# A change to a kernel

A Trainium2 kernel in raw Bass. Each change is traced through the code before it is run; then its result is given, and at the end why.

## The inputs

From the reference program:

~~~python
D_MODEL = 1024
BATCH = 1
SEQ = 256
DEPTH = 2
N_MEM = 256
HEAD_DIM = 64
SWA_HEADS = 8
SWA_KV_HEADS = 2
SWA_GROUP = SWA_HEADS // SWA_KV_HEADS
WINDOW = 128
SB_HEADS = 8
SB_BLOCK = 128
HGRN_HEAD_DIM = 128
HGRN_HEADS = D_MODEL // HGRN_HEAD_DIM
HGRN_CHUNK = 32
XA_HEADS = 4
XA_HEAD_DIM = D_MODEL // XA_HEADS
D_FF = 128 * ((8 * D_MODEL // 3 + 127) // 128)
CONV_WIDTH = 3
ROPE_THETA = 10000.0
EPS = 1e-6
N_EVEN = (DEPTH + 1) // 2
N_ODD = DEPTH // 2
SWA_Q_W = SWA_HEADS * HEAD_DIM
SWA_KV_W = SWA_KV_HEADS * HEAD_DIM
SB_W = SB_HEADS * HEAD_DIM
AB_IN = SWA_Q_W + 2 * SWA_KV_W + 3 * SB_W
AB_OUT = SWA_Q_W + SB_W
N_MIXERS = 2
POOL_WINDOWS = (2, 4, 8, 16)
POOL_GROUPS = len(POOL_WINDOWS)
POOL_GROUP_DIM = D_MODEL // POOL_GROUPS
N_HEADS = 16
N_KV_GROUPS = 4
HEADS_PER_GROUP = N_HEADS // N_KV_GROUPS
HEAD_DIM_2 = D_MODEL // N_HEADS
Q_DIM = N_HEADS * HEAD_DIM_2
KV_DIM = N_KV_GROUPS * HEAD_DIM_2
N_BRANCHES = 3
CMP_STRIDE = 16
CMP_BLOCK = 2 * CMP_STRIDE
def setup_inputs(seed=0):
    out = dict(first_inputs(seed))
    for name, value in second_inputs(seed + 1).items():
        if name != "x":
            out[name + "_2"] = value
    return out
def setup_inputs(seed=0):
    import zlib
    import numpy as np
    out = dict(_drawn_inputs(seed))
    spreads = {}
    factors = {'norm_cross': 8.0,
     'norm_mem': 5.31,
     'swa_q_norm': 5.954,
     'swa_k_norm': 7.579,
     'hgrn_o_norm': 3.441,
     'xa_q_norm': 8.0,
     'xa_k_norm': 7.681,
     'nsa_pe_k_2': 23.017,
     'nsa_pe_v_2': 3.737,
     'swa_sinks': 8.0}
    for name, (base, spread) in spreads.items():
        noise = np.random.default_rng([zlib.crc32(name.encode()), seed]).standard_normal(out[name].shape)
        drawn = base * np.exp(spread * noise) if base else spread * noise
        out[name] = __import__('jax').numpy.asarray(drawn.astype(out[name].dtype))
    for name, factor in factors.items():
        out[name] = (out[name] * factor).astype(out[name].dtype)
    return out
~~~

## The kernel

This version passes the check below. Parts that the changes do not touch are left out, as marked.

~~~python
from contextlib import ExitStack
import concourse.bass as bass
import numpy as np
from concourse import mybir
F32 = mybir.dt.float32
F32R = mybir.dt.float32r
I32 = mybir.dt.int32
U32 = mybir.dt.uint32
ALU = mybir.AluOpType
ACT = mybir.ActivationFunctionType
AX = mybir.AxisListType.X
P = 128
T = 256
D = 1024
NB = D // P
BLK = T
# ... lines 17 to 24 left out
HALF = MOE_FF // 2
ALPHA = 4.0 ** 0.25
NCMP = 15
# ... lines 28 to 36 left out
        self.name, self.kind, self.n, self.g, self.e, self.a = name, kind, n, g, e, a
# ... lines 38 to 51 left out
    for name, kind, n in order:
# ... lines 53 to 61 left out
PHASES, PER_EXPERT, SLOTS = plan()
ARENA = 53184
FIRST = SLOTS - 8 * PER_EXPERT
AHEAD = 3
STREAM = SLOTS + DEPTH
CONST = {}
# ... lines 68 to 84 left out
def build(nc, stream, x_in, mem_in, pos_in, params, consts, stage_consts, w1_in, out):
    ctx = ExitStack()
    with ctx:
        used = [(nc.sbuf_base + 31) // 32 * 32]
        placed = {}
        ctx.enter_context(nc.sbuf_tensor("arena", [P, ARENA], F32))
        def sb(name, cols, dt=F32):
            at = used[0]
# ... lines 93 to 96 left out
        def over(name, first, cols, dt=F32, skip=0):
            return nc.alloc_sbuf_tensor_at(name, [P, cols], dt, offset=placed[first] + skip * 4)
        def sem(name):
            return ctx.enter_context(nc.semaphore(name))
# ... lines 101 to 109 left out
        rstd = sb("rstd", BLK)
        const = sb("const", N_CONST)
        par = sb("par", N_PARAM)
        stage = sb("stage", 1024)
        zero = sb("zero", P, F32R)
        small = sb("small", 640)
# ... lines 116 to 124 left out
        rope_tmp = over("rope_tmp", "alo", 4 * BLK)
        ps = ctx.enter_context(nc.psum_tensor("ps", [P, 8, 512], F32))
        assert used[0] <= nc.sbuf_base, (used[0], nc.sbuf_base)
        def C(name, a=0, n=None):
            at, size = CONST[name]
            return const[:, at + a:at + (size if n is None else a + n)]
        def R(name, a=0, n=1):
            return par[:, PARAM[name][0] + a:PARAM[name][0] + a + n]
        def W(block, n=1):
            return work[:, block * BLK:(block + n) * BLK]
        def Wc(col, n):
            return work[:, col:col + n]
        def xb(b, n=1):
            return x[:, b * BLK:(b + n) * BLK]
        def banks(b, n=2):
            return ps[:, b:b + n, :].rearrange("p b c -> p (b c)")
        def r3(ap, b):
            return ap.rearrange("p (b c) -> p b c", b=b)
# ... lines 143 to 146 left out
        banks_drained = sem("banks_drained")
# ... lines 148 to 179 left out
        rope_rot = sem("rope_rot")
        heads_ready = sem("heads_ready")
        dup_ready = sem("dup_ready")
        dup_copied = sem("dup_copied")
        v_turned = sem("v_turned")
        v_copied = sem("v_copied")
        scores_ready = sem("scores_ready")
        mask_rounded = sem("mask_rounded")
# ... lines 188 to 193 left out
        o_drained = sem("o_drained")
# ... lines 195 to 222 left out
        gates_ready = sem("gates_ready")
        cmp_dup = sem("cmp_dup")
        cmp_cols = sem("cmp_cols")
        cmp_hidden = sem("cmp_hidden")
        cmp_bias = sem("cmp_bias")
        cmp_silu = sem("cmp_silu")
        cmp_kv = sem("cmp_kv")
        cmp_kv_copied = sem("cmp_kv_copied")
        cmp_rot = sem("cmp_rot")
        cmp_roped = sem("cmp_roped")
        cmp_scores = sem("cmp_scores")
        cmp_shifted = sem("cmp_shifted")
        cmp_exp = sem("cmp_exp")
# ... lines 236 to 241 stand in the diff
        top2_diff = sem("top2_diff")
        top2_exp = sem("top2_exp")
        cw_diag = sem("cw_diag")
        cw_ps = sem("cw_ps")
# ... lines 246 to 263 left out
        block = ctx.enter_context(nc.Block())
# ... lines 265 to 268 left out
        FEW_TAKE = 24 * BLK
        FEW_WEIGHT = Wc(32 * BLK, 2048)
# ... lines 271 to 273 left out
        FEW_GATE = 48 * BLK
        SWA_U, XA_U, NSA_U = 0, (4, 6), 8
        SWA_O, SB_O, XA_O, NSA_O = 0, 4, (8, 10), 12
        PROBS = [Wc(10752, 1024), Wc(11776, 1024), hf[:, 0:1024]]
# ... lines 278 to 288 stand in the diff
        SCORE_BANK = (0, 6)
        ident = ident_r[:, :].bitcast(F32)
        halves = lambda t, half: t.rearrange("p (n t) -> p n t", t=2 * half)
        hg_tiles = lambda t: t.rearrange("p (h n t) -> p h n t", h=8, n=2)
        HG_A = W(40, 12).rearrange("p (h n t) -> p h n t", h=8, n=3)
        SB_T = [Wc(4608 + 1024 * i, 1024) for i in range(2)]
# ... lines 295 to 298 left out
        def units(kind):
# ... lines 300 to 303 left out
            return [(0, qt, 0) for qt in range(2)]
# ... lines 305 to 307 left out
            return 4 * (1 - o % 2) if kind == "xa" else 4 + o % 2
        def hi_at(g, odd=0):
            return (g + odd * PER_EXPERT) % DEPTH
        def at_least(eng, s, value):
# ... lines 312 to 317 stand in the diff
            with eng.Fori(0, EXPERTS // 2) as pair:
                for odd in range(2):
                    body(pair * 2 + odd, odd)
        def wait_lo(eng, g, e=0):
# ... lines 322 to 326 left out
        def _(sp):
# ... lines 328 to 330 left out
            sp.dma_start(Wc(10752, 256).bitcast(I32), pos_in).then_inc(positions_loaded, 16)
# ... lines 332 to 349 left out
            sp.wait_ge(out_stored, 16 * QUARTERS)
        @block.gpsimd
        def _(pool):
            def split_lo(g, e=0, odd=0):
# ... lines 354 to 359 stand in the diff
                def expert(e, odd):
                    for g in range(FIRST + DEPTH, FIRST + DEPTH + PER_EXPERT):
                        split_lo(g, e, odd)
                expert_pairs(pool, expert)
        @block.scalar
        def _(act):
            chain = [0]
            def link(ins):
                chain[0] += 1
                ins.then_inc(act_step, 1)
                act.wait_ge(act_step, chain[0])
            def split_hi(g, e=0, odd=0):
# ... lines 372 to 374 left out
                nc.scalar.activation(whi[hi_at(g, odd)][:, :], raw[g % RAWS][:, :], ACT.Copy).then_inc(hi_ready, 1)
            def split_phase(name, then=None):
                ph = PHASES[name]
                for s in range(ph.n):
                    split_hi(ph.g + s + DEPTH)
                    if then is not None and s in then:
                        then[s]()
            def load_log_exp():
                act.preload_act_table_set("natural_log_exp_and_others")
            def norm_act(n, count, eps):
                act.wait_ge(sums_ready, n + 1)
                link(nc.scalar.activation(rstd[:, :], ps[:, 7, 0:BLK], ACT.Ln, scale=1.0 / count, bias=eps_ap(eps)))
                nc.scalar.activation(rstd[:, :], rstd[:, :], ACT.Exp, scale=-0.5).then_inc(rstd_ready, 1)
            def eps_ap(eps):
                return C("eps6") if eps == 1e-6 else C("eps5")
# ... lines 390 to 396 stand in the diff
                        u = u0 + step
                        act.wait_ge(negmax_ready, u + 1)
                        probs, s0, nk = PROBS[u % 3], STATS[u % 3], P * key_tiles(kind, us[step][1])
                        if kind == "swa":
                            nc.scalar.activation(small[:, s0 + 12:s0 + 16], small[:, s0 + 8:s0 + 12], ACT.Exp)
                        scores = banks(SCORE_BANK[u % 2])
# ... lines 403 to 407 left out
                    if step >= 2:
# ... lines 409 to 412 left out
                        nc.scalar.activation(r3(PT[u % 2], 4)[:, :, 0:nk], r3(banks(2), 4)[:, :, 0:nk], ACT.Copy).then_inc(pt_copied, 1)
                if kind != "swa":
                    load_log_exp()
            def ffn_act(layer, conv):
                for i in range(4):
# ... lines 418 to 421 left out
                    for s in range(ph.n):
                        if conv:
                            gate = Wc(512 * ((ph.g + s) % BANKS), BLK)
                            act.wait_ge(banks_drained, ph.e + s + 1)
                            nc.scalar.activation(gate, gate, ACT.Silu).then_inc(gate_act, 1)
# ... lines 427 to 431 left out
            def silu_gate(ph, s, e=0):
# ... lines 433 to 435 left out
                nc.scalar.activation(Wc(512 * bank, BLK), ps[:, bank, 0:BLK], ACT.Silu).then_inc(gate_act, 1)
# ... lines 437 to 497 left out
            def decay_factors(k):
                act.wait_ge(hg_d, k - 1)
                d = HG_D[k % 3]
                if HG_ROUNDS[k] == 0:
                    nc.scalar.activation(hg_tiles(d)[:, :, 0, :], hg_tiles(d)[:, :, 0, :], ACT.Exp)
                    nc.scalar.activation(hg_tiles(d)[:, :, 1, :], hg_tiles(W(8, 8))[:, :, 1, :], ACT.Exp).then_inc(hg_e, 1)
                else:
                    nc.scalar.activation(d, d, ACT.Exp).then_inc(hg_e, 1)
            for s in range(hg.n):
                if s >= 8:
                    act.wait_ge(slot_used, hg.g + s + 1)
                    act.wait_ge(banks_drained, hg.e + s)
                    nc.scalar.activation(HG_OUT[s], ps[:, (hg.g + s) % BANKS, :], ACT.Copy).then_inc(banks_drained, 1)
# ... lines 511 to 515 left out
                if s == 9:
                    act.wait_ge(hg_s, 3)
                    nc.scalar.activation(HG_A[:, :, 1, :], r3(banks(4), 8), ACT.Copy).then_inc(hg_a, 1)
                if 6 <= s <= 13 and s != 8:
                    decay_factors(s - 4 if s < 8 else s - 5)
                if 10 <= s <= 13:
                    j = s - 10
                    act.wait_ge(hg_turned, j + 1)
                    nc.scalar.activation(r3(hg_values[:, :], 2)[:, :, j * 256:(j + 1) * 256], r3(ps[:, 3, :], 2), ACT.Copy).then_inc(hg_kept, 1)
            act.wait_ge(banks_drained, hg.e + hg.n)
            nc.scalar.activation(W(24, 8), W(24, 8), ACT.Silu).then_inc(hg_gate, 1)
# ... lines 527 to 530 left out
            for c in range(QUARTERS):
                act.wait_ge(hg_osum, c + 1)
                chain[0] += 1
                nc.scalar.activation(W(8 + 2 * c, 2), ps[:, 4 + c, :], ACT.Ln, scale=1.0 / 128, bias=C("eps6")).then_inc(act_step, 1)
            for c in range(QUARTERS):
                act.wait_ge(act_step, chain[0] - 3 + c)
                nc.scalar.activation(W(8 + 2 * c, 2), W(8 + 2 * c, 2), ACT.Exp, scale=-0.5).then_inc(hg_orstd, 1)
            act.dma_start(stage[:, :], stage_consts[STAGE["pool"]]).then_inc(stage_loaded, 16)
# ... lines 539 to 541 left out
            split_phase("pool")
            norm_act(8, D, 1e-5)
            act.dma_start(stage[:, :], stage_consts[STAGE["nsa"]]).then_inc(stage_loaded, 16)
            act.dma_start(Wc(8192, 4480), w1_in).then_inc(w1_loaded, 16)
            ffn_act(2, False)
            norm_act(9, D, 1e-5)
# ... lines 548 to 562 stand in the diff
            act.wait_ge(top2_diff, 1)
            nc.scalar.activation(small[:, 504:506], small[:, 504:506], ACT.Exp).then_inc(top2_exp, 1)
            act.wait_ge(x_turned, 1)
            nc.scalar.activation(FEW_TOK, banks(3, 4), ACT.Copy).then_inc(x_tokens, 1)
            def few_keep_hi(e, j):
                act.wait_ge(few_turned, e * (2 * HALF) + (j + 1))
                nc.scalar.activation(few_act(ahi, j % HALF), ps[:, 7, 0:P], ACT.Copy).then_inc(few_act_hi, 1)
            def few_keep_y(e):
                act.wait_ge(slot_used, e * PER_EXPERT + (FIRST + PER_EXPERT))
                at_least(act, spread_out, e * 2)
                nc.scalar.activation(FEW_Y, banks(3), ACT.Copy).then_inc(y_kept, 1)
            def few_expert(e):
                for part in range(2):
                    gu, down = PHASES[f"moe_gu{part}"], PHASES[f"moe_down{part}"]
                    for s in range(gu.n):
# ... lines 578 to 582 left out
                        nc.scalar.activation(Wc(FEW_GATE + P * bank, P), ps[:, bank, 0:P], ACT.Silu).then_inc(gate_act, 1)
# ... lines 584 to 590 left out
            with act.If(few_flag(act)):
                for n, (col, bank, width) in enumerate(((0, 3, 2), (1024, 2, 1), (1536, 7, 1))):
                    act.wait_ge(spread_ps, n + 1)
                    nc.scalar.activation(Wc(FEW_GIVE + col, 512 * width), banks(bank, width), ACT.Copy).then_inc(spread_ready, 1)
# ... lines 595 to 610 left out
        def _(pe):
# ... lines 612 to 616 left out
            def keep_warm(bank, n):
                for _ in range(n):
                    mm(ps[:, bank, 0:BLK], zero[:, :], zero[:, :].unsqueeze(1).to_broadcast([P, 2, P]), start=True, stop=True)
# ... lines 620 to 637 left out
            def proj_pe(name, h, then=None, idle=0, norm=None):
                ph = PHASES[name]
                for s in range(ph.n):
                    proj_slot(ph, s, h=h, idle=0 if s else idle, norm=None if s else norm)
                    if then is not None and s in then:
                        then[s]()
# ... lines 644 to 687 left out
            def turn(dst, src):
                return nc.tensor.transpose(dst, src, ident)
            def softmax_pe(kind, u0, o0, q_at, k_at, v_at, cmp=None):
                us = units(kind)
                branches = 2 if kind == "nsa" else 1
                for step in range(len(us) + 3):
                    if step < len(us):
                        u = u0 + step
                        g, qt, br = us[step]
# ... lines 697 to 709 left out
                        for h in range(4):
                            at = place(kind, h)
                            for last_c, (q, kk) in zip((False, True) if kind == "xa" else (True,), zip(q_at(g, h, qt), k_at(g, h, br))):
                                last = mm(ps[:, bank + at // 2, (at % 2) * 256:(at % 2) * 256 + nk], q, kk[:, 0:nk],
                                          start=kind == "xa" and not last_c, stop=last_c, skip_group_check=True)
                        last.then_inc(scores_ready, 1)
                    if 2 <= step <= len(us) + 1:
# ... lines 717 to 722 stand in the diff
                            for kt in range(key_tiles(kind, us[step - 2][1])):
                                n = h * 2 + kt
                                last = turn(ps[:, 2 + n // 4, (n % 4) * P:(n % 4 + 1) * P],
                                            PROBS[u % 3][:, h * 256 + kt * P:h * 256 + (kt + 1) * P])
                        last.then_inc(pt_ready, 1)
                    if step >= 3:
                        u = u0 + step - 3
                        g, qt, br = us[step - 3]
# ... lines 731 to 738 left out
                        if cmp is not None and br == 0:
                            for h in range(4):
                                vc, pc = cmp(g, h, qt)
                                mm(out_at(h), vc, pc, start=h < 2, stop=False, skip_group_check=True)
                        for h in range(4):
                            at = 2 * place(kind, h)
# ... lines 745 to 756 left out
            def xa_pe(layer, h):
                proj_pe(f"kv{layer}", h, idle=22, then={1: lambda: norm_pe(layer * 4 + 2)})
                def turn_values():
                    pe.wait_ge(banks_drained, PHASES[f"kv{layer}"].e + PHASES[f"kv{layer}"].n)
# ... lines 761 to 764 left out
                    last.then_inc(v_turned, 1)
# ... lines 766 to 820 left out
            for st in range(6):
                if st < 4:
                    u = st
                    at_least(pe, z_masked, u)
                    for h in range(2):
                        rows = slice(64 * h, 64 * h + 64)
# ... lines 827 to 889 left out
            pe.wait_ge(banks_drained, hg.e + hg.n)
# ... lines 891 to 918 left out
            pe.wait_ge(banks_drained, ph.e)
            for g in range(4):
                keep_warm(7, 0 if g else 20)
                pe.wait_ge(h_ready, QUARTERS * 12 + g + 1)
                for b in range(2):
                    for c in range(2):
                        w = slice(((g * 2 + b) * 2 + c) * P, ((g * 2 + b) * 2 + c + 1) * P)
                        m = slice((2 * g + c) * BLK, (2 * g + c + 1) * BLK)
                        last = split_mm(ps[:, g, b * BLK:(b + 1) * BLK], hi[:, w], lo[:, w], hh[:, m], hl[:, m],
                                        c == 0, c == 1)
                last.then_inc(pool_ps if g < 3 else slot_used, 1)
            layer_norm_pe(0, lambda c: pe.wait_ge(pool_added, c + 1) if c < 3 else pe.wait_ge(banks_drained, ph.e + 1), 24)
# ... lines 931 to 1015 stand in the diff
            keep_warm(7, 24)
            for b in range(NB):
                if b % 2 == 0:
                    pe.wait_ge(x_ready, QUARTERS * 2 + b // 2 + 1)
                mm(ps[0:8, 0, 0:BLK], R("router", b * 8, 8), xb(b), start=(b == 0), stop=(b == NB - 1)).then_inc(logits_t, 1)
            keep_warm(7, 4)
# ... lines 1022 to 1047 left out
            def few_gu(gu, s, e, j):
# ... lines 1049 to 1052 left out
                for c in range(NB):
                    at = slice(c * P, (c + 1) * P)
# ... lines 1055 to 1138 left out
        def _(dve):
            chain, order = [0], [dve_step]
            V = nc.vector
            def step(ins):
                chain[0] = chain[0] + 1
                ins.then_inc(order[0], 1)
            def sync():
                dve.wait_ge(order[0], chain[0])
            def link(ins):
                step(ins)
                sync()
            def split_lo(g, e=0, odd=0):
                dve.wait_ge(hi_ready, e * PER_EXPERT + (g + 1))
                V.tensor_tensor(wlo[g % RAWS][:, :], raw[g % RAWS][:, :], whi[hi_at(g, odd)][:, :].bitcast(F32),
                                ALU.subtract).then_inc(lo_ready[g % RAWS], 1)
            def drain(ph, s, write):
                dve.wait_ge(slot_used, ph.g + s + 1)
                write((ph.g + s) % BANKS, s).then_inc(banks_drained, 1)
            def proj_copy(name, b0, then=None):
                ph = PHASES[name]
                for s in range(ph.n):
                    split_lo(ph.g + s + AHEAD)
                    drain(ph, s, lambda bank, s: V.tensor_copy(Wc(s * 512 + b0 * BLK, 512), ps[:, bank, :]))
                    if then is not None and s in then:
                        then[s]()
                dve.wait_ge(banks_drained, ph.e + ph.n)
# ... lines 1165 to 1238 left out
            def softmax_dve(kind, u0, o0, o_blocks):
                us = units(kind)
                branches = 2 if kind == "nsa" else 1
                for st in range(len(us) + 3):
                    if st < len(us):
                        u = u0 + st
                        g, qt, br = us[st]
# ... lines 1246 to 1254 left out
                    if 1 <= st <= len(us):
                        u = u0 + st - 1
                        g, qt, br = us[st - 1]
# ... lines 1258 to 1262 left out
                        if kind == "nsa":
                            at = 64 + qt * 48 + g * 12
                            coef = small[:, s0 + 16:s0 + 20].rearrange("p (par j) -> p par j", par=2)
# ... lines 1266 to 1271 left out
                    if st >= 3:
                        u = u0 + st - 3
                        g, qt, br = us[st - 3]
# ... lines 1275 to 1278 left out
            def evacuate(o, blocks, col, bank, width=P):
                b0, n = blocks
# ... lines 1281 to 1335 left out
            def split_act(s, f):
                at = slice(s * BLK, (s + 1) * BLK)
# ... lines 1338 to 1385 left out
            def rope(dst, rot_ps, n, cos, sin, tmp):
                wide = lambda t: t.unsqueeze(1).to_broadcast([P, n, t.shape[-1]])
                link(V.tensor_tensor(r3(tmp, n), r3(rot_ps, n), wide(sin), ALU.mult))
                link(V.tensor_tensor(r3(dst, n), r3(dst, n), wide(cos), ALU.mult))
                return V.tensor_tensor(dst, dst, tmp, ALU.add)
# ... lines 1391 to 1393 left out
            def round_mask(loads):
                dve.wait_ge(stage_loaded, 16 * loads)
                V.tensor_copy(mask_r[:, :], stage[:, 0:512]).then_inc(mask_rounded, 1)
# ... lines 1397 to 1485 left out
            def decays(k):
# ... lines 1487 to 1494 left out
                else:
                    half = P >> lv
# ... lines 1497 to 1500 left out
            def weigh(k):
                lv, d = HG_ROUNDS[k], HG_D[k % 3]
                half = P >> lv if lv else P
# ... lines 1504 to 1511 left out
            def keep(k):
# ... lines 1513 to 1515 left out
                at = 0 if lv == "diag" else lv
# ... lines 1517 to 1580 left out
            for g in range(4):
                if g < 3:
                    dve.wait_ge(pool_ps, g + 1)
                else:
                    dve.wait_ge(slot_used, PHASES["pool"].g + 1)
                for c in (2 * g, 2 * g + 1):
                    ins = V.scalar_tensor_tensor(out=xb(c), in0=ps[:, c // 2, (c % 2) * BLK:(c % 2 + 1) * BLK],
                                                 scalar=R("pool_scale", c), in1=xb(c), op0=ALU.mult, op1=ALU.add)
                ins.then_inc(pool_added if g < 3 else banks_drained, 1)
            dve.wait_ge(pool_added, 3)
            dve.wait_ge(banks_drained, PHASES["pool"].e + 1)
            split_lo(PHASES["pool"].g + AHEAD)
# ... lines 1593 to 1668 stand in the diff
            split_lo(FIRST + AHEAD)
            layer_norm(2, 16, last=True)
            dve.wait_ge(logits_t, NB)
            V.tensor_copy(W(50)[0:8, :], ps[0:8, 0, 0:BLK]).then_inc(logits_kept, 1)
            dve.wait_ge(logits_ps, 1)
            link(V.tensor_copy(small[:, 448:464], ps[:, 1, 0:16]))
            for tt in range(2):
# ... lines 1676 to 1681 left out
            V.tensor_tensor(small[:, 504:506], small[:, 465:474:8], small[:, 464:473:8], ALU.subtract).then_inc(top2_diff, 1)
# ... lines 1683 to 1700 left out
            with dve.If(few_flag(dve)):
                def take_of(n):
                    at, place_at = FEW_TAKE + n * P, 448 + (n % 2) * 8 + n // 2
                    return V.tensor_scalar(work[:, at:at + P], C("places"), small[:, place_at:place_at + 1], None, ALU.is_equal)
                def keep_gathered(e):
                    dve.wait_ge(gathered_ps, e + 1)
                    V.tensor_copy(hh[:, 0:1024], banks(5)).then_inc(few_x_hi, 1)
                    dve.wait_ge(few_x_hi, e + 1)
                    V.tensor_tensor(hl[:, 0:1024], banks(5), hh[:, 0:1024].bitcast(F32), ALU.subtract).then_inc(gathered, 1)
# ... lines 1710 to 1723 left out
                def few_keep_lo(e, j):
                    at = slice(j % HALF * P, (j % HALF + 1) * P)
                    dve.wait_ge(few_act_hi, e * (2 * HALF) + (j + 1))
                    V.tensor_tensor(alo[:, at], ps[:, 7, 0:P], ahi[:, at].bitcast(F32), ALU.subtract).then_inc(act_ready, 1)
                def add_y(e, r):
                    half = slice(1024 * r, 1024 * (r + 1))
# ... lines 1730 to 1818 left out
def _constants():
    i = np.arange(P)
    freq = (np.float32(10000.0) ** (-np.arange(0, 64, 2, dtype=np.float32) / np.float32(64))).astype(np.float32)
    lane = freq[i % 32][:, None]
    rot = np.zeros((P, P), np.float32)
# ... lines 1824 to 1844 left out
    for lv in range(1, HG_LEVELS + 1):
        half = P >> lv
# ... lines 1847 to 1850 left out
    nsa = np.concatenate([by_query(k <= q), np.cos(ang), np.sin(ang)], 1)
# ... lines 1852 to 1867 left out
def kernel(**inputs):
# ... lines 1869 to 1886 left out
    gates = v["nsa_w_in_2"][0][:, 20 * P:].reshape(NB, P, 48).transpose(1, 0, 2).reshape(P, 384)
# ... lines 1888 to 1901 left out
~~~

## The check

Each version is built for the chip and then run in the instruction-level simulator with its race detector on. The run must end, and the outputs must be finite and agree with the reference within bounds. A version can fail by a data race, a semaphore race, a deadlock, NaN or inf, wrong values, a read of memory that it has not written, or a refusal by the build. The simulator fills memory that was never written with NaN and refuses most reads of bytes that still belong to an earlier tile. The race detector takes semaphore waits and drains, with what follows from them, as order. Queue order serves between TensorE's matmuls and transposes, except in the row-tile case below; on another engine it does not order a compute instruction's write after an earlier compute instruction's read, whatever the distance. It also counts as data races, when nothing orders them, two engines on one PSUM bank and 32-partition quadrant, reads included; two matmuls from different row tiles of one tiling mode into one bank and quadrant; and two Pool instructions in which different Q7 cores both read or both write the same 16 partitions, the cores being counted from each operand's start partition. A wait on an engine's compute instruction covers its earlier compute instructions. Most reads of SBUF or PSUM bytes last written under another tensor's name are refused, padding included.

## Change 1, to the kernel above

~~~diff
--- before.py
+++ after.py
@@ -236,6 +236,8 @@
         cmp_probs = sem("cmp_probs")
         cmp_turned = sem("cmp_turned")
         cmp_ready = sem("cmp_ready")
+        nsa_roped = sem("nsa_roped")
+        keys_swapped = sem("keys_swapped")
         logits_t = sem("logits_t")
         logits_kept = sem("logits_kept")
         logits_ps = sem("logits_ps")
@@ -278,11 +280,14 @@
         MEAN_BANK = (4, 0, 3, 0)
         STATS = (0, 32, 576)
         PT = [probs_t[:, 1024 * i:1024 * (i + 1)] for i in range(2)]
+        NSA_SLOTS = (4, 5, 0, 1, 2, 3, 6, 8, 7, 9)
         ROPED = (0, 2, 4, 6, 12, 16)
-        ROPE_BANK = (3, 4, 5, 6, 0, 1)
-        CMP_GROUPS = 7
+        ROPE_BANK = (3, 4, 5, 6, 3, 4)
+        CMP_LANE = 66
         CMP_COLS = (20 * BLK, 24 * BLK)
-        PCT = (2048, 8192)
+        CMP_V = Wc(8192, 512)
+        CMP_P = Wc(8704, 1024)
+        CMP_PT = Wc(9728, 1024)
         HG_D = [hg_d0[:, :], hg_d1[:, :], hf[:, :]]
         HG_ROUNDS = ["diag", 7, 0, 1, 2, 3, 4, 5, 6]
         HG_OUT = [W((2 * s + 8) if s < 4 else (2 * s - 8 if s < 8 else 2 * s), 2) for s in range(16)]
@@ -312,6 +317,9 @@
             if not (isinstance(value, int) and value <= 0):
                 eng.wait_ge(s, value)
         def source_of(g):
+            p = g - PHASES["nsa_in"].g
+            if 0 <= p < len(NSA_SLOTS):
+                return PHASES["nsa_in"].g + NSA_SLOTS[p]
             s = g - PHASES["hg_in"].g
             return g + 4 if 0 <= s < 4 else (g - 4 if 4 <= s < 8 else g)
         def expert_pairs(eng, body):
@@ -354,6 +362,11 @@
                 pool.wait_ge(hi_ready, e * PER_EXPERT + (g + 1))
                 nc.gpsimd.tensor_tensor(wlo[g % RAWS][:, :], raw[g % RAWS][:, :], whi[hi_at(g, odd)][:, :].bitcast(F32),
                                         ALU.subtract).then_inc(lo_ready[g % RAWS], 1)
+            for n, b0 in enumerate((12, 16)):
+                pool.wait_ge(nsa_roped, 5 + n)
+                for half in range(2):
+                    there, here = slice(64 * half, 64 * half + 64), slice(64 - 64 * half, 128 - 64 * half)
+                    pool.dma_start(W(28 + 2 * n, 2)[there, :], W(b0, 2)[here, :]).then_inc(keys_swapped, 16)
             with pool.If(few_flag(pool)):
                 pass
             with pool.Else():
@@ -390,7 +403,8 @@
             def load_exp():
                 act.preload_act_table_set("exp_and_others")
             def softmax_act(kind, u0):
-                load_exp()
+                if kind != "nsa":
+                    load_exp()
                 us = units(kind)
                 for step in range(len(us) + 2):
                     if step < len(us):
@@ -548,15 +562,27 @@
             def branch_gates():
                 act.wait_ge(gates_ps, 1)
                 nc.scalar.activation(small[:, 64:160], ps[:, 7, 0:96], ACT.Sigmoid).then_inc(gates_ready, 1)
-            split_phase("nsa_in", {7: branch_gates})
-            act.wait_ge(cmp_bias, 1)
-            for br in range(2):
-                ins = nc.scalar.activation(small[:, 160 + 60 * br:220 + 60 * br], ps[:, 7, 128 * br + 128:128 * br + 188],
-                                           ACT.Silu, bias=small[:, 280 + br:281 + br])
-            ins.then_inc(cmp_silu, 1)
-            load_exp()
-            act.wait_ge(cmp_shifted, 1)
-            nc.scalar.activation(Wc(10240, 480), Wc(10240, 480), ACT.Exp).then_inc(cmp_exp, 1)
+            def cmp_hidden_silu():
+                act.wait_ge(cmp_bias, 1)
+                hidden = [ps[:, 7, 128 + 128 * br:192 + 128 * br].rearrange("p (g n) -> p g n", g=4)[:, :, 0:NCMP] for br in range(2)]
+                nc.scalar.activation(small[:, 160:220].rearrange("p (g n) -> p g n", g=4), hidden[0], ACT.Silu, bias=small[:, 280:281])
+                for g in range(4):
+                    ins = nc.scalar.activation(CMP_V[:, g * P:(g + 1) * P].rearrange("p (h n) -> p h n", h=4)[:, :, 0:NCMP],
+                                               hidden[1][:, g:g + 1, :].to_broadcast([P, 4, NCMP]), ACT.Silu, bias=small[:, 281:282])
+                ins.then_inc(cmp_silu, 1)
+                load_exp()
+            def cmp_exponentials():
+                act.wait_ge(cmp_shifted, 1)
+                rows = CMP_P.rearrange("p (a c) -> p a c", c=32)[:, :, 0:NCMP]
+                nc.scalar.activation(rows, rows, ACT.Exp).then_inc(cmp_exp, 1)
+            def cmp_probs_kept():
+                act.wait_ge(cmp_turned, 1)
+                nc.scalar.activation(CMP_PT, banks(5), ACT.Copy).then_inc(cmp_ready, 1)
+            split_phase("nsa_in", {2: branch_gates, 4: cmp_hidden_silu, 7: cmp_exponentials, 8: cmp_probs_kept})
+            act.wait_ge(v_turned, 4)
+            nc.scalar.activation(W(24, 2), ps[:, 4, :], ACT.Copy)
+            act.wait_ge(v_turned, 5)
+            nc.scalar.activation(W(26, 2), ps[:, 3, :], ACT.Copy).then_inc(v_copied, 1)
             softmax_act("nsa", NSA_U)
             split_phase("nsa_out")
             norm_act(10, D, 1e-5)
@@ -717,6 +743,8 @@
                         u = u0 + step - 2
                         if kind == "xa" and step == 2:
                             keep_warm(4, 8)
+                        if kind == "nsa" and step == 2:
+                            pe.wait_ge(v_copied, 4)
                         pe.wait_ge(probs_ready, u + 1)
                         at_least(pe, pt_copied, u)
                         for h in range(4):
@@ -931,85 +959,94 @@
             ffn_pe(2, 14, norm=8, idle=32)
             layer_norm_pe(1, lambda c: pe.wait_ge(acc_drained, QUARTERS * 2 + c + 1), 14)
             e_nsa = PHASES["nsa_in"].e
-            def group_copies():
-                pe.wait_ge(banks_drained, e_nsa + 6)
-                for br in range(2):
-                    for g in range(4):
-                        last = mm(ps[:, 3 + g // 2 + 2 * br, (g % 2) * 256:(g % 2 + 1) * 256], C(f"dup{g % 2}"),
-                                  W(8 + 2 * br + g // 2), start=True, stop=True)
-                last.then_inc(cmp_dup, 1)
-            def half_turns(which):
-                for n in which:
-                    for b in range(2):
-                        last = mm(ps[:, ROPE_BANK[n], b * 256:(b + 1) * 256], C("rot"), W(ROPED[n] + b), start=True, stop=True)
-                last.then_inc(rope_rot, 1)
-            def gates_and_query_turns():
+            def branch_gates():
                 pe.wait_ge(w1_loaded, 16)
                 for tt in range(2):
                     for c in range(NB):
                         last = mm(ps[:, 7, tt * 48:(tt + 1) * 48], x[:, c * BLK + tt * P:c * BLK + (tt + 1) * P],
                                   Wc(12288 + c * 48, 48), start=(c == 0), stop=(c == NB - 1))
                 last.then_inc(gates_ps, 1)
+            def group_copies():
+                pe.wait_ge(banks_drained, e_nsa + 2)
+                for br in range(2):
+                    for g in range(4):
+                        last = mm(ps[:, 3 + g // 2 + 2 * br, (g % 2) * 256:(g % 2 + 1) * 256], C(f"dup{g % 2}"),
+                                  W(8 + 2 * br + g // 2), start=True, stop=True)
+                last.then_inc(cmp_dup, 1)
+            def half_turn(n, p):
+                pe.wait_ge(banks_drained, e_nsa + p + 1)
+                if n >= 4:
+                    pe.wait_ge(nsa_roped, n - 3)
+                for b in range(2):
+                    last = mm(ps[:, ROPE_BANK[n], b * 256:(b + 1) * 256], C("rot"), W(ROPED[n] + b), start=True, stop=True)
+                last.then_inc(rope_rot, 1)
+            def hidden_layers():
                 pe.wait_ge(cmp_cols, 1)
-                half_turns(range(4))
-            def hidden_layers():
+                half_turn(0, 2)
                 pe.wait_ge(gates_ready, 1)
                 for br in range(2):
                     for j in range(16):
-                        cols = Wc(CMP_COLS[br], CMP_GROUPS * P).rearrange("p (g m) -> p g m", g=CMP_GROUPS)[:, :, j:j + 8 * (NCMP - 1) + 1:8]
-                        last = mm(ps[:, 7, 128 * br + 128:128 * br + 128 + CMP_GROUPS * NCMP], Wc(8192 + 2048 * br + j * P, P), cols,
+                        at = CMP_COLS[br] + j % 8 * CMP_LANE + j // 8
+                        last = mm(ps[:, 7, 128 * br + 128:128 * br + 193], Wc(8192 + 2048 * br + j * P, P), Wc(at, 65),
                                   start=(j == 0), stop=(j == 15))
                 last.then_inc(cmp_hidden, 1)
-            proj_pe("nsa_in", 15, idle=32, norm=9, then={6: group_copies, 7: gates_and_query_turns, 8: hidden_layers})
-            pe.wait_ge(banks_drained, e_nsa + PHASES["nsa_in"].n)
-            half_turns((4, 5))
-            pe.wait_ge(cmp_silu, 1)
-            mm(ps[:, 2, 0:60], R("w2_k", 0, 128), small[:, 160:220], start=True, stop=True)
-            for g in range(4):
-                last = mm(ps[0:NCMP, 2, 64 + g * 64:64 + (g + 1) * 64], small[:, 220 + g * NCMP:220 + (g + 1) * NCMP], R("w2_v", 0, 64),
-                          start=True, stop=True)
-            last.then_inc(cmp_kv, 1)
-            keep_warm(7, 10)
-            pe.wait_ge(cmp_kv_copied, 1)
-            mm(ps[:, 3, 0:60], C("rot"), small[:, 288:348], start=True, stop=True).then_inc(cmp_rot, 1)
-            keep_warm(7, 8)
-            pe.wait_ge(cmp_roped, 1)
-            for qt in range(2):
-                for h in range(16):
-                    g, rows = h // 4, slice(64 * (h % 2), 64 * (h % 2) + 64)
-                    at = (qt * 8 + h // 2) * NCMP
-                    last = mm(ps[:, 4 + h % 2, at:at + NCMP], W(h // 2)[rows, qt * P:(qt + 1) * P],
-                              small[rows, 288 + g * 15:288 + g * 15 + 15], start=True, stop=True)
-            last.then_inc(cmp_scores, 1)
-            pe.wait_ge(heads_ready, 4)
-            for n, b0 in enumerate((12, 16)):
+            def compressed():
+                half_turn(2, 4)
+                pe.wait_ge(cmp_silu, 1)
+                mm(ps[:, 7, 0:60], R("w2_k", 0, 128), small[:, 160:220], start=True, stop=True)
                 for g in range(4):
-                    last = mm(ps[:, 2 * n + g // 2, (g % 2) * 256:(g % 2 + 1) * 256], C(f"dup{g % 2}"), W(b0 + g // 2),
-                              start=True, stop=True)
-            last.then_inc(dup_ready, 1)
-            for n, b0 in enumerate((14, 18)):
+                    last = mm(ps[:, 7, 64 + g * 64:64 + (g + 1) * 64], CMP_V[:, g * P:(g + 1) * P], R("w2_v", 0, 64), start=True, stop=True)
+                last.then_inc(cmp_kv, 1)
+            def compressed_half_turn():
+                half_turn(3, 5)
+                pe.wait_ge(cmp_kv_copied, 1)
+                mm(ps[:, 7, 352:412], C("rot"), small[:, 288:348], start=True, stop=True).then_inc(cmp_rot, 1)
+            def compressed_scores():
+                half_turn(4, 6)
+                pe.wait_ge(cmp_roped, 1)
+                pe.wait_ge(nsa_roped, 4)
+                for qt in range(2):
+                    for h in range(16):
+                        g, rows = h // 4, slice(64 * (h % 2), 64 * (h % 2) + 64)
+                        at = (qt * 8 + h // 2) * NCMP
+                        last = mm(ps[:, 6 + h % 2, at:at + NCMP], W(h // 2)[rows, qt * P:(qt + 1) * P],
+                                  small[rows, 288 + g * 15:288 + g * 15 + 15], start=True, stop=True)
+                last.then_inc(cmp_scores, 1)
+            def compressed_turns():
+                half_turn(5, 7)
+                pe.wait_ge(cmp_probs, 1)
+                for n in range(8):
+                    last = turn(ps[:, 5 + n // 4, (n % 4) * P:(n % 4 + 1) * P], CMP_P[:, n * P:(n + 1) * P])
+                last.then_inc(cmp_turned, 1)
+            def value_turns(bank, b0):
                 for tt in range(2):
                     for b in range(2):
-                        last = turn(ps[:, 6 + n, (tt * 2 + b) * P:(tt * 2 + b + 1) * P], W(b0 + b)[:, tt * P:(tt + 1) * P])
-            last.then_inc(v_turned, 1)
-            pe.wait_ge(cmp_probs, 1)
-            pe.wait_ge(dup_copied, 2)
-            pe.wait_ge(v_copied, 4)
-            for n in range(4):
-                for h in range(8):
-                    head = (n // 2) * 8 + h
-                    last = turn(ps[0:NCMP, 2 * n + h // 4, (h % 4) * P:(h % 4 + 1) * P],
-                                Wc(10240 + ((head % 2) * 16 + (n % 2) * 8 + head // 2) * NCMP, NCMP))
-            last.then_inc(cmp_turned, 1)
-            pe.wait_ge(dup_copied, 2)
+                        last = turn(ps[:, bank, (tt * 2 + b) * P:(tt * 2 + b + 1) * P], W(b0 + b)[:, tt * P:(tt + 1) * P])
+                last.then_inc(v_turned, 1)
+            proj_pe("nsa_in", 15, idle=32, norm=9, then={1: branch_gates, 2: group_copies, 3: hidden_layers, 4: lambda: half_turn(1, 3),
+                                                         5: compressed, 6: compressed_half_turn, 7: compressed_scores,
+                                                         8: compressed_turns})
+            pe.wait_ge(nsa_roped, 6)
+            value_turns(4, 14)
+            pe.wait_ge(banks_drained, e_nsa + PHASES["nsa_in"].n)
+            value_turns(3, 18)
+            pe.wait_ge(mask_rounded, 2)
             pe.wait_ge(cmp_ready, 1)
-            pe.wait_ge(mask_rounded, 2)
+            pe.wait_ge(keys_swapped, 64)
+            def nsa_key(g, h, br):
+                rows, block = slice(64 * (h % 2), 64 * (h % 2) + 64), (28 if (g + h) % 2 else 12)
+                if block == 12:
+                    return W(12 + 4 * br + g // 2)[rows, :]
+                return W(28 + 2 * br + g // 2)[rows, :]
+            def nsa_compressed(g, h, qt):
+                lane, tile = 2 * (g % 2) + h // 2, 4 * qt + 2 * (h % 2) + g // 2
+                rows = slice(32 * lane, 32 * lane + NCMP)
+                return rstd[rows, g * 64:(g + 1) * 64], CMP_PT[rows, tile * P:(tile + 1) * P]
             softmax_pe("nsa", NSA_U, NSA_O,
                        lambda g, h, qt: [W(2 * g + h // 2)[64 * (h % 2):64 * (h % 2) + 64, qt * P:(qt + 1) * P]],
-                       lambda g, h, br: [W(20 + 4 * br + g)[64 * (h % 2):64 * (h % 2) + 64, :]],
-                       lambda g, h, kt, br: Wc(7168 + 512 * br + kt * 256 + g * 64, 64),
-                       cmp=lambda g, h, qt: (rstd[0:NCMP, g * 64:(g + 1) * 64],
-                                             Wc(PCT[g // 2] + ((g % 2) * 4 + h) * 256 + qt * P, P)[0:NCMP, :]))
+                       lambda g, h, br: [nsa_key(g, h, br)],
+                       lambda g, h, kt, br: Wc(24 * BLK + 512 * br + kt * 256 + g * 64, 64),
+                       cmp=nsa_compressed)
             proj_pe("nsa_out", 16)
             layer_norm_pe(2, lambda c: pe.wait_ge(banks_drained, PHASES["nsa_out"].e + c + 1), 20)
             pe.wait_ge(rstd_ready, 11)
@@ -1593,76 +1630,87 @@
             layer_norm(0, 0)
             conv_ffn(2, None, ALPHA)
             layer_norm(1, 8)
-            def cmp_clear():
-                for br in range(2):
-                    step(V.memset(Wc(CMP_COLS[br] + 4 * P, 3 * P), 0.0))
-                sync()
+            def cmp_bias_columns():
                 for br, pe_name in enumerate(("pe_k", "pe_v")):
-                    step(V.tensor_copy(Wc(CMP_COLS[br] + 4 * P, 16), R(pe_name, 0, 16)))
+                    lanes = Wc(CMP_COLS[br], 8 * CMP_LANE).rearrange("p (j c) -> p j c", c=CMP_LANE)
+                    step(V.tensor_copy(lanes[:, :, 64:66], R(pe_name, 0, 16).rearrange("p (n j) -> p j n", n=2)))
             def cmp_columns():
                 dve.wait_ge(cmp_dup, 1)
                 for br in range(2):
+                    lanes = Wc(CMP_COLS[br], 8 * CMP_LANE).rearrange("p (j c) -> p c j", c=CMP_LANE)
                     for odd in range(2):
                         rows = slice(64 * odd, 64 * odd + 64)
-                        ins = V.tensor_copy(Wc(CMP_COLS[br], 512)[rows, :].rearrange("p (g m) -> p g m", g=4),
-                                            banks(3 + 2 * br)[rows, :].rearrange("p (g m two) -> p g m two", g=4, two=2)[:, :, :, odd])
+                        ins = V.tensor_copy(lanes[rows, 0:64, :], banks(3 + 2 * br)[rows, :].rearrange("p (n j two) -> p n j two", j=8, two=2)[:, :, :, odd])
                         if (br, odd) != (1, 1):
                             step(ins)
                 ins.then_inc(cmp_cols, 1)
-            def nsa_rope(which, turned):
-                dve.wait_ge(rope_rot, turned)
+            def nsa_rope(n):
+                dve.wait_ge(rope_rot, 2 + n)
                 dve.wait_ge(stage_loaded, 64)
-                for n in which:
-                    ins = rope(W(ROPED[n], 2), ps[:, ROPE_BANK[n], :], 2, stage[:, 512:768], stage[:, 768:1024], rope_tmp[:, 2 * (n % 2) * BLK:2 * (n % 2) * BLK + 2 * BLK])
-                    if n < 5:
-                        step(ins)
-                return ins
-            proj_copy("nsa_in", 0, {0: lambda: round_mask(4), 1: cmp_clear, 7: cmp_columns, 8: lambda: nsa_rope(range(4), 2)})
-            dve.wait_ge(cmp_hidden, 1)
-            V.tensor_copy(small[:, 280:282], ps[:, 7, 188:317:128]).then_inc(cmp_bias, 1)
-            nsa_rope((4, 5), 3).then_inc(heads_ready, 1)
-            dve.wait_ge(cmp_kv, 1)
-            step(V.tensor_copy(rstd[0:NCMP, :], ps[0:NCMP, 2, 64:320]))
-            V.tensor_copy(small[:, 288:348], ps[:, 2, 0:60]).then_inc(cmp_kv_copied, 1)
-            dve.wait_ge(cmp_rot, 1)
-            dve.wait_ge(cmp_kv_copied, 1)
-            rope(small[:, 288:348], ps[:, 3, 0:60], 4, C("cend_cos"), C("cend_sin"), small[:, 348:408]).then_inc(cmp_roped, 1)
-            dve.wait_ge(cmp_scores, 1)
-            rows_of = lambda t: t.rearrange("p (h n) -> p h n", n=NCMP)
-            wide = lambda t: t.unsqueeze(2).to_broadcast([P, 32, NCMP])
-            pc = Wc(10240, 480)
-            for n in range(4):
-                odd, qt = n // 2, n % 2
-                step(V.scalar_tensor_tensor(out=rows_of(pc[:, n * 120:(n + 1) * 120]),
-                                            in0=rows_of(ps[:, 4 + odd, qt * 120:(qt + 1) * 120]), scalar=64 ** -0.5,
-                                            in1=C("cmp_mask", qt * 15, 15).unsqueeze(1).to_broadcast([P, 8, NCMP]),
-                                            op0=ALU.mult, op1=ALU.add))
-            sync()
-            link(V.tensor_reduce(small[:, 512:544], rows_of(pc), AX, ALU.max))
-            V.tensor_tensor(rows_of(pc), rows_of(pc), wide(small[:, 512:544]), ALU.subtract).then_inc(cmp_shifted, 1)
-            dve.wait_ge(cmp_exp, 1)
-            link(V.tensor_reduce(small[:, 544:576], rows_of(pc), AX, ALU.add))
-            link(V.reciprocal(small[:, 544:576], small[:, 544:576]))
-            dve.wait_ge(gates_ready, 1)
-            for n in range(4):
-                odd, qt = n // 2, n % 2
-                rows = small[:, 544 + 8 * n:552 + 8 * n]
-                step(V.scalar_tensor_tensor(out=rows, in0=rows, scalar=C("cmp_any", qt, 1),
-                                            in1=small[:, 64 + qt * 48 + odd * 3:64 + qt * 48 + odd * 3 + 43:6],
-                                            op0=ALU.mult, op1=ALU.mult))
-            sync()
-            V.tensor_tensor(rows_of(pc), rows_of(pc), wide(small[:, 544:576]), ALU.mult).then_inc(cmp_probs, 1)
-            dve.wait_ge(dup_ready, 2)
-            V.tensor_copy(W(20, 8), banks(0, 4)).then_inc(dup_copied, 1)
-            dve.wait_ge(v_turned, 4)
-            V.tensor_copy(W(28, 4), banks(6, 2)).then_inc(v_copied, 1)
-            dve.wait_ge(cmp_turned, 1)
-            for n in range(4):
-                ins = V.tensor_copy(r3(Wc(PCT[n // 2], 2048)[0:NCMP, :], 8)[:, :, (n % 2) * P:(n % 2 + 1) * P],
-                                    banks(2 * n)[0:NCMP, :].rearrange("p (h t) -> p h t", h=8))
-                if n < 3:
-                    step(ins)
-            ins.then_inc(cmp_ready, 1)
+                rope(W(ROPED[n], 2), ps[:, ROPE_BANK[n], :], 2, stage[:, 512:768], stage[:, 768:1024],
+                     rope_tmp[:, 2 * (n % 2) * BLK:2 * (n % 2) * BLK + 2 * BLK]).then_inc(nsa_roped, 1)
+            def cmp_hidden_bias():
+                dve.wait_ge(cmp_hidden, 1)
+                V.tensor_copy(small[:, 280:282], ps[:, 7, 192:321:128]).then_inc(cmp_bias, 1)
+            def cmp_kept():
+                dve.wait_ge(cmp_kv, 1)
+                step(V.tensor_copy(rstd[:, :], ps[:, 7, 64:320]))
+                V.tensor_copy(small[:, 288:348], ps[:, 7, 0:60]).then_inc(cmp_kv_copied, 1)
+            def cmp_rope():
+                dve.wait_ge(cmp_rot, 1)
+                dve.wait_ge(cmp_kv_copied, 1)
+                rope(small[:, 288:348], ps[:, 7, 352:412], 4, C("cend_cos"), C("cend_sin"), small[:, 348:408]).then_inc(cmp_roped, 1)
+            def cmp_softmax():
+                dve.wait_ge(cmp_scores, 1)
+                rows = CMP_P.rearrange("p (a c) -> p a c", c=32)[:, :, 0:NCMP]
+                wide = lambda t: t.unsqueeze(2).to_broadcast([P, 32, NCMP])
+                for n in range(4):
+                    qt, odd = n // 2, n % 2
+                    step(V.scalar_tensor_tensor(out=rows[:, 8 * n:8 * n + 8, :],
+                                                in0=ps[:, 6 + odd, qt * 120:(qt + 1) * 120].rearrange("p (a n) -> p a n", n=NCMP),
+                                                scalar=64 ** -0.5, in1=C("cmp_mask", qt * 15, 15).unsqueeze(1).to_broadcast([P, 8, NCMP]),
+                                                op0=ALU.mult, op1=ALU.add))
+                sync()
+                link(V.tensor_reduce(small[:, 512:544], rows, AX, ALU.max))
+                V.tensor_tensor(rows, rows, wide(small[:, 512:544]), ALU.subtract).then_inc(cmp_shifted, 1)
+                dve.wait_ge(cmp_exp, 1)
+                link(V.tensor_reduce(small[:, 544:576], rows, AX, ALU.add))
+                link(V.reciprocal(small[:, 544:576], small[:, 544:576]))
+                dve.wait_ge(gates_ready, 1)
+                for n in range(4):
+                    qt, odd = n // 2, n % 2
+                    coef = small[:, 544 + 8 * n:552 + 8 * n]
+                    step(V.scalar_tensor_tensor(out=coef, in0=coef, scalar=C("cmp_any", qt, 1),
+                                                in1=small[:, 64 + qt * 48 + odd * 3:64 + qt * 48 + odd * 3 + 43:6],
+                                                op0=ALU.mult, op1=ALU.mult))
+                sync()
+                V.tensor_tensor(rows, rows, wide(small[:, 544:576]), ALU.mult).then_inc(cmp_probs, 1)
+            ph = PHASES["nsa_in"]
+            for p in range(ph.n):
+                split_lo(ph.g + p + AHEAD)
+                drain(ph, p, lambda bank, s: V.tensor_copy(W(2 * NSA_SLOTS[s], 2), ps[:, bank, :]))
+                if p == 0:
+                    round_mask(4)
+                if p == 1:
+                    cmp_bias_columns()
+                if p == 2:
+                    cmp_columns()
+                if p == 3:
+                    nsa_rope(0)
+                    cmp_hidden_bias()
+                if p == 4:
+                    nsa_rope(1)
+                if p == 5:
+                    nsa_rope(2)
+                    cmp_kept()
+                if p == 6:
+                    nsa_rope(3)
+                    cmp_rope()
+                if p == 7:
+                    nsa_rope(4)
+                    cmp_softmax()
+                if p == 8:
+                    nsa_rope(5)
             softmax_dve("nsa", NSA_U, NSA_O, lambda g: (2 * g, 2))
             attention_whole(NSA_O + 8)
             proj_add("nsa_out", ALPHA)
~~~

### Trace

1. The hunks.
- Semaphores: adds `nsa_roped`, `keys_swapped`.
- Constants: `NSA_SLOTS`, `ROPE_BANK` (3,4,5,6,3,4), `CMP_LANE` 66, `CMP_V` = work cols 8192..8703, `CMP_P` = 8704..9727, `CMP_PT` = 9728..10751.
- `source_of`: permutes the weight slots of `nsa_in`.
- Pool: four DMAs swap the 64-partition halves of `W(12,2)`, `W(16,2)` into `W(28,2)`, `W(30,2)`.
- `softmax_act`: no `load_exp` for nsa.
- ScalarE: Silu into `small[:,160:220]` and `CMP_V`, Exp on `CMP_P`, copy of banks 5,6 to `CMP_PT`, banks 4,3 to `W(24,2)`, `W(26,2)`.
- `softmax_pe`: `v_copied` ≥ 4 at step 2.
- TensorE: compressed branch moved into the `then` hooks of `nsa_in`; banks 3 to 7; new `nsa_key`, `nsa_compressed`.
- VectorE: lane layout, ropes one at a time, `cmp_softmax` on 32-wide rows, own drain loop.

2. Slot order. Position p drains into `W(2*NSA_SLOTS[p], 2)`: p0→8, p1→10, p2→0, p3→2, p4→4, p5→6, p6→12, p7→16, p8→14, p9→18. `group_copies` reads blocks 8..11 after `banks_drained ≥ e_nsa+2`, i.e. p0 and p1. `half_turn(0,2)` waits for e+3 (block 0), `half_turn(4,6)` for e+7 (block 12), `half_turn(5,7)` for e+8 (block 16). Each wait names the drain of the block read.

3. Deadlock? PE hook 3 waits `cmp_cols`; VectorE gives it at p=2 after `cmp_dup`, which PE hook 2 gives after drains p0, p1. Hook 5 waits `cmp_silu`: ScalarE s=4 needs `cmp_bias`, VectorE p=3, which needs `cmp_hidden` from hook 3. Hook 8 waits `cmp_probs`: VectorE p=7 needs `cmp_scores` (hook 7) and `cmp_exp` (ScalarE s=7, after `cmp_shifted`). VectorE's `split_lo(g+7+AHEAD)` needs only `split_hi` issued before that ScalarE hook if DEPTH ≥ 3; DEPTH and the waits inside `split_hi` and `proj_slot` are left out. No cycle forms among the printed waits.

4. Counts. The old code waited `rope_rot ≥ 2` after its first increment, so the base is 1; `nsa_rope(n)` waits 2+n, the (n+1)-th of six increments. `v_turned` old wait 4 after one increment, base 3; new increments give 4 and 5, both waited. `v_copied` base 3, one increment, wait 4. `keys_swapped`: four DMAs × 16 = 64, and the only wait is on the full 64. All agree.

5. Lanes. Each branch has 8 × 66 = 528 columns at 5120 and 6144. `cmp_columns` writes c 0..63 of every lane in both partition halves; `cmp_bias_columns` writes c 64,65. The matmul reads `Wc(at, 65)` with at = lane·66 + j//8, so c 0..64 or 1..65; all written, and `cmp_cols` covers the earlier bias copies on the same engine. Outputs are bank 7 cols 128..192 and 256..320; the bias read `192:321:128` takes 192 and 320. For j<8 c=64 is `pe[j]`, for j≥8 c=65 is `pe[8+j%8]`. Indices match.

6. Bank 7 by turns. Gates (cols 0..95) are read by ScalarE; the hidden matmuls wait `gates_ready`. VectorE's bias read follows `cmp_hidden`; ScalarE's Silu follows `cmp_bias`; `compressed` waits `cmp_silu`; `cmp_kept` waits `cmp_kv`; the rot matmul waits `cmp_kv_copied`; scores wait `cmp_roped`. The chain has no gap. Banks 3,4 reuse: `half_turn(4)` waits `nsa_roped ≥ 1`, `half_turn(5)` ≥ 2. Bank 6 scores wait `nsa_roped ≥ 4`. Turns into banks 5,6 wait `cmp_probs`, which covers rope 2 and the score reads.

7. Row tiles in scores: even h (rows 0..63) go to bank 6, odd h to bank 7, so one row tile per bank.

8. `CMP_V` and `CMP_P` over w1. `act.dma_start(Wc(8192, 4480), w1_in)` fills cols 8192..12671 under the name `work`. `CMP_V`, `CMP_P`, `CMP_PT` all lie inside. Are the unwritten pads read? `compressed` reads all of `CMP_V[:, g*P:(g+1)*P]` and the turns all of `CMP_P`, where only 15 of each 32 columns are new. The pads hold w1 values written by the DMA: finite, same tensor. They produce only output partitions 32·lane+15..31, copied to `rstd` and `CMP_PT` and not read by `rows = slice(32*lane, 32*lane+NCMP)`. The overwrite of w1 follows `cmp_hidden` through `cmp_bias` (ScalarE) and directly (VectorE p=3). No unwritten read here.

9. `W(24,2)` = cols 6144..6655 overlaps the second lane block; its last reader is the hidden matmul, before `v_turned ≥ 4` in PE order. `value_turns(4,14)` waits `nsa_roped ≥ 6`, issued after drain p8 (block 14) and after the bank 4 read. `value_turns(3,18)` waits all drains. Closed. The Pool DMAs wait `nsa_roped` 5 and 6, the ropes of blocks 12 and 16; their readers wait for 64.

10. `nsa_key`: group g lies in block g//2, half g%2. For (g+h) even the half h%2 equals g%2, original block; otherwise the swapped copy. Stationary and moving rows start on the same partition.

11. `nsa_compressed`. Layout: n = 2qt+odd, a = 8n + head//2, head//2 = 2g + h//2; tile a//4 = 4qt + 2odd + g//2, lane a%4 = 2(g%2) + h//2. The formula matches. The operands now start at partition 32·lane with 15 rows. The Trainium skill, "TensorE: Matmul & The Clock Gate", states that the row tile position follows the operands' start partition. The loop is `for h in range(4): mm(out_at(h), vc, pc, start=h < 2, ...)` with no wait between. For g=0: h=0,1 in row tile 0, h=2,3 in row tile 32. For g=1: 64 and 96. Before the change all four started at partition 0.

12. Do two row tiles meet in one bank and quadrant? `out_at` is left out. The printed lines bound it: `vc` has 64 columns, so each output is 64 partitions × 128 columns; `evacuate` takes one `bank` for blocks `(2*g, 2)`; queries place head h at rows 64·(h%2) of block 2g + h//2. `start=h < 2` gives a start to two matmuls only. The Trainium skill, "PSUM — Partial Sum Buffer", states that a start clears the bits over bank × written quadrants, so h=0 and h=1 each clear one region and h=2,3 rely on those regions. Hence h=2 shares bank and quadrants with h=0 or h=1. Both of these run in row tile 0 and h=2 in row tile 32, same 32-row mode. The same page states that different row tiles may not write one bank at once without software synchronisation, and the check excludes queue order across row tiles. No semaphore lies among the four matmuls.

13. Remaining: start partition 96 is among the listed positions 0/32/64/96. ScalarE's bank 3 copy against the step-2 turns into banks 2,3 is covered by the new `v_copied` wait. Whether the removed `dve.wait_ge(banks_drained, ...)` and `heads_ready` increment bear on lines left out stays open.

14. Weighing. Counts, layouts and bank hand-overs close on printed waits. The fault of step 12 is met at the first nsa output unit (g=0, br=0), on every schedule, and the detector should report it as a PSUM conflict between row tiles. Forecast: a data race.

Verdict before the run: it fails with a data race (chance of passing: 10 in 100).

### Result

The version failed with a data race.

~~~text
PsumBankConflict: PSUM bank conflict (core 0): PE WRITE(ps) and the earlier PE WRITE(ps) both use PSUM bank 4, partitions 0-31, and nothing orders them: the earlier instruction is PE instruction #9787 and engine PE is only synchronized with PE instructions through #9774. PSUM collision: two Tensor Engine matmuls from different row tiles (stationary operands at SBUF partitions 0 and 32, tiling mode 32x64) write the same PSUM bank quadrant (partitions 0-63 and 0-63) without ordering. The PE array runs different row tiles of one tiling mode concurrently; on trn2 this is NRT error 1004 (PSUM_COLLISION) at 4 or more fp32 columns per matmul and silently wrong sums at 1-2 columns.
Prior Instruction I-15378 :  PE Matmult wait:S[o_drained]>=11 out=[dt.float32@ps_set+2048:[[4096, 64], [1, 128]]] in=[dt.float32@work_79_set+9728:[[13312, 15], [1, 128]], dt.float32@rstd_71_set:[[256, 15], [1, 64]]] start_tensor_calc=True stop_tensor_calc=False tile_size=(32, 64) tile_position=(0, 0) 
Current Instruction I-15380 :  PE Matmult out=[dt.float32@ps_set+2176:[[4096, 64], [1, 128]]] in=[dt.float32@work_79_set+435712:[[13312, 15], [1, 128]], dt.float32@rstd_71_set+8192:[[256, 15], [1, 64]]] start_tensor_calc=False stop_tensor_calc=False tile_size=(32, 64) tile_position=(32, 0) 
~~~

## Trying a fix

Step 12 found it: in bank 4, partitions 0-63, I-15378 (h=0, row tile 0) and I-15380 (h=2, row tile 32) meet unordered. One row tile per group is needed; lane `g` for all four heads supplies it without a new wait.

~~~diff
--- before.py
+++ after.py
@@ -1009,5 +1009,5 @@
                     for h in range(16):
                         g, rows = h // 4, slice(64 * (h % 2), 64 * (h % 2) + 64)
-                        at = (qt * 8 + h // 2) * NCMP
+                        at = (qt * 8 + h // 2 % 2 * 4 + g) * NCMP
                         last = mm(ps[:, 6 + h % 2, at:at + NCMP], W(h // 2)[rows, qt * P:(qt + 1) * P],
                                   small[rows, 288 + g * 15:288 + g * 15 + 15], start=True, stop=True)
@@ -1040,5 +1040,5 @@
                 return W(28 + 2 * br + g // 2)[rows, :]
             def nsa_compressed(g, h, qt):
-                lane, tile = 2 * (g % 2) + h // 2, 4 * qt + 2 * (h % 2) + g // 2
+                lane, tile = g, 4 * qt + 2 * (h % 2) + h // 2
                 rows = slice(32 * lane, 32 * lane + NCMP)
                 return rstd[rows, g * 64:(g + 1) * 64], CMP_PT[rows, tile * P:(tile + 1) * P]
@@ -1680,7 +1680,8 @@
                 for n in range(4):
                     qt, odd = n // 2, n % 2
-                    coef = small[:, 544 + 8 * n:552 + 8 * n]
+                    coef = small[:, 544 + 8 * n:552 + 8 * n].rearrange("p (i g) -> p i g", i=2)
+                    gate = small[:, 64 + qt * 48:112 + qt * 48].rearrange("p (g i f) -> p i g f", g=4, i=2)[:, :, :, odd * 3]
                     step(V.scalar_tensor_tensor(out=coef, in0=coef, scalar=C("cmp_any", qt, 1),
-                                                in1=small[:, 64 + qt * 48 + odd * 3:64 + qt * 48 + odd * 3 + 43:6],
+                                                in1=gate,
                                                 op0=ALU.mult, op1=ALU.mult))
                 sync()
~~~

All four compressed matmuls of a group now start at partition 32·g, so queue order serves between them; the next use of the bank follows `o_drained`. Score position 4·(h//2) + g, h counted within the group, gives tile 4·qt + 2·(h%2) + h//2 and lane g, and the gates are read in that order. The risks are the permuted gate view and a fault hidden in left-out softmax lines. A pass is likely. Chance of passing: 82 in 100.

The patched version passed the check.

The run confirms that one row tile per group closes the conflict, and that the permuted scores and gates keep the values within bounds; the patched version was not run on a chip. The patch cures the fault and adds no wait. It gives up the two row tiles per group. One row tile per group is enough but not the only way, as the word "needed" in the try suggests: a wait between the two row tiles would also order the writes. The try is also too broad about `o_drained`: `stop=False` points to the value matmuls of the same unit as the bank's next use, before any drain, and their lines are left out. That the uses by later units follow `o_drained` is a reading of left-out lines; the message shows that wait for one matmul.

## Why change 1 failed

The rule that decides the case comes from the message and from the Trainium skill, "PSUM — Partial Sum Buffer": different row tiles of one tiling mode must not write one bank and quadrant unsynchronised. The loop `mm(out_at(h), vc, pc, start=h < 2, ...)` also stands in the passing kernel. There `rstd[0:NCMP, ...]` kept every head in row tile 0, so queue order sufficed.

A chip would be harmed: the skill page reports error 1004 from 4 fp32 columns up, and these matmuls write 128.

The trace in hindsight. Steps 11 and 12 decided it: the lane formula gave the heads of one group two row tiles, and `start=h < 2` implied a shared bank region.

Step 12 inferred the left-out `out_at`; the message confirms the shared bank and partitions for heads 0 and 2. Step 3 rested on DEPTH and on unprinted waits in `split_hi` and `proj_slot`; the patched version ran to its end, so no deadlock hid there. Step 13 left open the removed `banks_drained` wait and `heads_ready` increment. Both removals stand in the patched version, which passed, so neither hid a second fault that the check reports.

To carry over. When a change moves the operands of small-K matmuls to different 32-partition starts, list the row tile and the output bank and quadrant of each matmul issued with no wait between them. Two row tiles of one tiling mode writing one bank and quadrant need a wait or an explicit drain between them, or a layout that puts the matmuls in one row tile or their outputs apart in PSUM.
